# A change to a kernel

A Trainium2 kernel in raw Bass. Each change is traced through the code before it is run; then its result is given, and at the end why.

## The inputs

From the reference program:

~~~python
D_MODEL = 1024
BATCH = 1
SEQ = 512
DEPTH = 2
DEC_BATCH = 8
DEC_SEQ = 8
PAST_LEN = 4096
PAGE_SIZE = 128
N_EVEN = (DEPTH + 1) // 2
N_ODD = DEPTH // 2
CONV_A_DIM = D_MODEL // 2
CONV_A_W = 3
DN_HEADS = 4
DN_HEAD_DIM = (D_MODEL // 2) // DN_HEADS
DN_DIM = DN_HEADS * DN_HEAD_DIM
DN_CONV_W = 4
DN_CHUNK = 64
EVEN_IN = 3 * CONV_A_DIM + 4 * DN_DIM + 2 * DN_HEADS
RET_HEADS = 8
RET_QK_DIM = D_MODEL // RET_HEADS
RET_V_DIM = 2 * D_MODEL // RET_HEADS
RET_CHUNK = 64
ODD_IN = 2 * D_MODEL + 4 * D_MODEL
ROPE_BASE = 10000.0
D_FF = ((-(-8 * D_MODEL // 3) + 255) // 256) * 256
EPS = 1e-6
GN_EPS = 1e-5
kernel_name = "hybrid_conv_deltanet_retention_step"
F32 = jnp.float32
_drawn_inputs = setup_inputs
def setup_inputs(seed: int = 0) -> dict:
    key = jax.random.key(seed)
    ks = jax.random.split(key, 32)
    nrm = lambda k, shape, s: jax.random.normal(k, shape, F32) * s
    dt = jnp.exp(jax.random.uniform(ks[10], (N_EVEN, DN_HEADS), F32, np.log(1e-3), np.log(1e-1)))
    return {
        "x_prompt": nrm(ks[0], (BATCH, SEQ, D_MODEL), 1.0),
        "x_sample": nrm(ks[1], (DEC_BATCH, DEC_SEQ, D_MODEL), 1.0),
        "state_conv_a": nrm(ks[2], (N_EVEN, DEC_BATCH, CONV_A_W - 1, CONV_A_DIM), 1.0),
        "state_conv_qkv": nrm(ks[3], (N_EVEN, DEC_BATCH, DN_CONV_W - 1, 3 * DN_DIM), 1.0),
        "state_delta": nrm(ks[4], (N_EVEN, DEC_BATCH, DN_HEADS, DN_HEAD_DIM, DN_HEAD_DIM), 0.1),
        "state_ret": nrm(ks[5], (N_ODD, DEC_BATCH, RET_HEADS, RET_QK_DIM, RET_V_DIM), 1.0),
        "norm_mix": 1.0 + nrm(ks[6], (DEPTH, D_MODEL), 0.02),
        "norm_ffn": 1.0 + nrm(ks[7], (DEPTH, D_MODEL), 0.02),
        "final_norm": 1.0 + nrm(ks[8], (D_MODEL,), 0.02),
        "even_w_in": nrm(ks[9], (N_EVEN, D_MODEL, EVEN_IN), D_MODEL ** -0.5),
        "even_conv_a": nrm(ks[11], (N_EVEN, CONV_A_W, CONV_A_DIM), CONV_A_W ** -0.5),
        "even_conv_qkv": nrm(ks[12], (N_EVEN, DN_CONV_W, 3 * DN_DIM), DN_CONV_W ** -0.5),
        "even_a_log": jnp.log(jax.random.uniform(ks[13], (N_EVEN, DN_HEADS), F32, 1.0, 16.0)),
        "even_dt_bias": dt + jnp.log(-jnp.expm1(-dt)),
        "even_dn_norm": 1.0 + nrm(ks[14], (N_EVEN, DN_HEAD_DIM), 0.02),
        "even_w_out": nrm(ks[15], (N_EVEN, D_MODEL, D_MODEL), D_MODEL ** -0.5),
        "odd_w_in": nrm(ks[16], (N_ODD, D_MODEL, ODD_IN), D_MODEL ** -0.5),
        "odd_gn_g": 1.0 + nrm(ks[17], (N_ODD, 2 * D_MODEL), 0.02),
        "odd_gn_b": nrm(ks[18], (N_ODD, 2 * D_MODEL), 0.02),
        "odd_w_out": nrm(ks[19], (N_ODD, 2 * D_MODEL, D_MODEL), (2 * D_MODEL) ** -0.5),
        "ffn_w_gate": nrm(ks[20], (DEPTH, D_MODEL, D_FF), D_MODEL ** -0.5),
        "ffn_w_up": nrm(ks[21], (DEPTH, D_MODEL, D_FF), D_MODEL ** -0.5),
        "ffn_w_down": nrm(ks[22], (DEPTH, D_FF, D_MODEL), D_FF ** -0.5),
    }
def setup_inputs(seed=0):
    import zlib
    import numpy as np
    out = dict(_drawn_inputs(seed))
    spreads = {}
    factors = {'norm_ffn': 3.006,
     'final_norm': 2.991,
     'even_dn_norm': 6.645,
     'odd_gn_g': 6.752,
     'odd_gn_b': 6.799}
    for name, (base, spread) in spreads.items():
        noise = np.random.default_rng([zlib.crc32(name.encode()), seed]).standard_normal(out[name].shape)
        drawn = base * np.exp(spread * noise) if base else spread * noise
        out[name] = __import__('jax').numpy.asarray(drawn.astype(out[name].dtype))
    for name, factor in factors.items():
        out[name] = (out[name] * factor).astype(out[name].dtype)
    return out
~~~

## The kernel

This version passes the check below. Parts that the changes do not touch are left out, as marked.

~~~python
from contextlib import ExitStack
import numpy as np
import concourse.bass as bass
from concourse import mybir
F32 = mybir.dt.float32
F32R = mybir.dt.float32r
ALU = mybir.AluOpType
ACT = mybir.ActivationFunctionType
ds = bass.ds
P = 128
D = 1024
KT = D // P
TP = 512
NB, LS = 8, 8
TS = NB * LS
T = TP + TS
HALF = T // 2
FIRST_TOKENS = HALF
NC = TP // P
CA = D // 2
DN_H, DN_D = 4, 128
RET_H, RET_V = 8, 256
# ... lines 23 to 27 left out
WA, WQ = 3, 4
# ... lines 29 to 163 left out
class Steps:
    def __init__(self, sem, names):
        self.sem, self.names, self.at = sem, names, 0
    def done(self, ins, name):
        assert self.names[self.at % len(self.names)] == name, (name, self.names[self.at % len(self.names)])
        self.at += 1
        ins.then_inc(self.sem, 1)
    def wait(self, eng, i, name):
        eng.wait_ge(self.sem, i * len(self.names) + self.names.index(name) + 1)
MASKS = (1, 2, 4, 8, 16, 32, 64)
SQUARE = 32
SPREAD = P // 4
def constants():
    j, i = np.arange(P)[:, None], np.arange(P)[None, :]
    same = (j // LS == i // LS)[:TS, :TS]
    def spread_rows(a):
        rows = np.zeros((P, a.shape[1]))
# ... lines 181 to 184 left out
    ident, ones = (i == j), np.ones((P, P))
# ... lines 186 to 213 left out
ROWS_1 = 72
COL_CONV_A, COL_CONV_Q, COL_DN = ROWS_1, ROWS_1 + WA * 4, ROWS_1 + WA * 4 + WQ * 12
ROWS_2 = WA * 4 + WQ * 12 + 1
# ... lines 217 to 238 left out
def build(nc, x_prompt, x_sample, state_conv_a, state_conv_qkv, state_delta, state_ret, norm_mix, norm_ffn,
# ... lines 240 to 245 left out
    with ctx:
        def sb(stack, name, shape, dt=F32):
            return stack.enter_context(nc.sbuf_tensor(name, [P] + shape, dt))
        def sem(name):
            return ctx.enter_context(nc.semaphore(name))
        x = sb(ctx, "x", [KT, T])
        xn_hi = sb(ctx, "xn_hi", [KT, T], F32R)
# ... lines 253 to 258 left out
        cols = sb(ctx, "cols", [ROWS_1 + ROWS_2])
        eps = sb(ctx, "eps", [2])
        dtb, nega = sb(ctx, "dtb", [DN_H]), sb(ctx, "nega", [DN_H])
        spare = sb(ctx, "spare", [RAW_LAG + 2])
        n_sq, n_ss, n_rs = sb(ctx, "n_sq", [2, T]), sb(ctx, "n_ss", [T]), sb(ctx, "n_rs", [T])
        ident, ones, block = every[:, 0:P], every[:, P:2 * P], every[:, 2 * P:2 * P + NB]
        gather, pair = every[:, 2 * P + NB:2 * P + NB + TS], every[:, 2 * P + NB + TS:]
        y_rs = sb(ctx, "y_rs", [NC + 1])
        out_a, out_q = sb(ctx, "out_a", [4, 2 + 2 * NB]), sb(ctx, "out_q", [3, 4, 3 + 3 * NB])
        acc = ctx.enter_context(nc.psum_tensor("acc", [P, 2, 2, 512], F32))
        mx = ctx.enter_context(nc.psum_tensor("mx", [P, 4, 512], F32))
        with ExitStack() as m:
            n_xf = sb(m, "n_xf", [4, T])
            x_in = sb(m, "x_in", [NC + 1, D])
            rows_1 = sb(m, "rows_1", [P])
            rows_2 = sb(m, "rows_2", [P])
            rows_a = sb(m, "rows_a", [CA])
            rows_q = sb(m, "rows_q", [3 * CA])
        with ExitStack() as m:
# ... lines 278 to 303 left out
            ce = sb(m, "ce", [2 * P + 2 * TS + len(MASKS) * P])
# ... lines 305 to 347 left out
            both = sb(m, "both", [T])
            orv = sb(m, "orv", [T])
            oyh = sb(m, "oyh", [2, T], F32R)
            oyl = sb(m, "oyl", [2, T], F32R)
# ... lines 352 to 359 stand in the diff
        w_ready = sem("w_ready")
        multiplied = sem("multiplied")
# ... lines 362 to 367 stand in the diff
        q_lo = [sem("norm_lo_even"), sem("norm_lo_odd")]
        q_low = sem("norm_lo_late")
        f_raw = [sem(f"ffn_raw_in_{s}") for s in range(4)]
        f_hi, f_mul, f_x = sem("ffn_w_hi"), sem("ffn_multiplied"), sem("ffn_x_added")
        f_low = [sem("ffn_w_lo_gpsimd"), sem("ffn_w_lo_vector")]
        f_part = sem("ffn_x_part")
        s_sum, r_dve, r_act, r_h, p_dve, p_act, t_dve, t_act, t_pool = (Steps(sem("ffn_" + n), N) for n, N in (
            ("sums", SUMS), ("round_vector", ROUND_DVE), ("round_scalar", ROUND_ACT), ("round_hidden", ROUND_H), ("plain_vector", PLAIN_DVE),
            ("plain_scalar", PLAIN_ACT), ("t_vector", T_DVE), ("t_scalar", T_ACT), ("t_gpsimd", T_POOL)))
        state_in, state_free = sem("state_in"), sem("state_sent")
        ret_in, ret_free = sem("ret_in"), sem("ret_sent")
        rows_turned, rows_copied, rows_sent = sem("rows_turned"), sem("rows_copied"), sem("rows_sent")
        y_norm, y_turned, y_sent = sem("y_scaled"), sem("y_turned"), [sem("y_sent_0"), sem("y_sent_1")]
        y_row_v, y_row_s = sem("y_rows_by_vector"), sem("y_rows_by_scalar")
        e_pe, e_act, e_dve, e_pool = (Steps(sem("even_" + n), N) for n, N in (
            ("tensor", E_PE), ("scalar", E_ACT), ("vector", E_DVE), ("gpsimd", E_POOL)))
        a_pe, a_act, a_dve = (Steps(sem("gates_" + n), N) for n, N in (
            ("tensor", A_PE), ("scalar", A_ACT), ("vector", A_DVE)))
        o_pe, o_act, o_dve, o_pool = (Steps(sem("odd_" + n), N) for n, N in (
            ("tensor", O_PE), ("scalar", O_ACT), ("vector", O_DVE), ("gpsimd", O_POOL)))
        rotary = Steps(sem("odd_rotary"), ROTARY)
# ... lines 389 to 394 stand in the diff
            return ((acc[:, p, 0, 512 - FIRST_TOKENS:512], slice(0, FIRST_TOKENS)),
# ... lines 396 to 404 left out
        def emptied(eng, phase, i, n):
            eng.wait_ge(drained[plan.pair(phase, n)], plan.drained(phase, i, n) + 1)
# ... lines 407 to 410 left out
        def each_chunk(a):
            return a.unsqueeze(1).to_broadcast([P, NC, P])
# ... lines 413 to 418 left out
        O_K, O_Q, O_UNITS = D, 0, (2 * D, 2 * D + P, 4 * D, 4 * D + P)
        def load(sp, phase, i, j, dst, src, slots=1):
# ... lines 421 to 423 left out
            sp.dma_start(dst(raw[:, s, :]), src).then_inc(raw_in[s], 16)
# ... lines 425 to 428 left out
        def split_hi(act, phase, i, j, n=KT, again=False, first=False):
# ... lines 430 to 433 left out
            nc.scalar.activation(w_hi[:, d, 0:n * P], raw[:, s, 0:n * P], ACT.Copy).then_inc(hi_ready, 1)
# ... lines 435 to 447 left out
        def unit(pe, phase, i, j, a=0, b=KT, wait_norm=None, wait_late=None):
# ... lines 449 to 452 left out
            for k in range(a, b):
                hi, lo = w_hi[:, d, k * P:(k + 1) * P], w_lo[:, d, k * P:(k + 1) * P]
                if wait_late is not None:
                    pe.wait_ge(q_hi, wait_late * KT + k + 1)
# ... lines 457 to 460 left out
                pe.wait_ge(q_hi, wait_norm * KT + k + 1)
                for n, (w, mv) in enumerate(((hi, xn_hi), (lo, xn_hi), (hi, xn_lo))):
                    if mv is xn_lo:
                        pe.wait_ge(q_lo[k % 2], (wait_norm * KT + k) // 2 + 1)
# ... lines 465 to 473 left out
        def late_units(pe, norm, one, other):
            unit(pe, one[0], 0, one[1], 0, KT - 2, wait_late=norm)
            norm_sum(pe, norm)
# ... lines 477 to 492 left out
                    ins.then_inc(multiplied, 1)
# ... lines 494 to 500 stand in the diff
                pe.wait_ge(q_ss, ADDED[k] + first)
                for h in range(2):
                    ins = nc.tensor.matmul(mx[:, h, 0:HALF], ones, n_ss[:, h * HALF:(h + 1) * HALF], start=True,
                                           stop=first == KT)
# ... lines 505 to 511 stand in the diff
                ins.then_inc(q_sum if t == KT - 1 else q_ss, 1)
        LN_EXP, SILU = "natural_log_exp_and_others", "silu_and_others"
        def load_table(name):
            nc.scalar.preload_act_table_set(name)
        def square(act, k, t):
            if k in NORM_AFTER:
                emptied(act, *NORM_AFTER[k](t))
            else:
                act.wait_ge(f_x, feed.added(k // 2 - 1, len(WIDTHS) - 1, t))
            if t >= 2:
                act.wait_ge(q_ss, ADDED[k] + t - 1)
            nc.scalar.activation(n_sq[:, t % 2, :], x[:, t, :], ACT.Square).then_inc(q_sq, 1)
        def gain(k, t):
            return cols[:, COL_NORM[k] + t:COL_NORM[k] + t + 1]
        def square_and_scale(act, k, t):
            square(act, k, t)
            nc.scalar.activation(xn_hi[:, t, :], x[:, t, :], ACT.Copy, scale=gain(k, t)).then_inc(q_hi, 1)
        def square_and_weigh(act, k, t):
            square(act, k, t)
            nc.scalar.activation(x[:, t, :], x[:, t, :], ACT.Copy, scale=gain(k, t)).then_inc(y_norm, 1)
        def y_bank(c):
            return acc[:, c - 2, :, :] if c in (2, 3) else mx[:, 2:4, :] if c == 1 else mx[:, 0:2, :]
        def late_low(dve, k, t):
            dve.wait_ge(q_hi, k * KT + t + 1)
# ... lines 536 to 555 stand in the diff
                pool.wait_ge(q_ss, ADDED[k] + t)
                nc.gpsimd.tensor_tensor(n_ss[:, :], n_ss[:, :], n_sq[:, t % 2, :], ALU.add).then_inc(q_ss, 1)
        def low_part(eng, k, t):
            eng.wait_ge(q_hi, k * KT + t + 1)
# ... lines 560 to 582 stand in the diff
            dst = x[:, m, :] if isinstance(m, int) else x[:, m, :].rearrange("p a n -> p (a n)")
            nc.vector.tensor_tensor(dst, pair_view(p), dst, ALU.add).then_inc(drained[p], 1)
# ... lines 585 to 619 left out
        def operand_hi(act, layer, op):
# ... lines 621 to 626 left out
            nc.scalar.activation(ring_hi[:, feed.slot(layer, op), 0:src.shape[1]], src, ACT.Copy).then_inc(f_hi, 1)
# ... lines 628 to 647 left out
        def raw_given_back(sp, layer, m, c=len(WIDTHS) - 1):
# ... lines 649 to 688 left out
        def ffn_tensor(pe, layer):
# ... lines 690 to 694 left out
            def plain(op, unit_, half, low=None):
                r = take(op)
                for j in range(KT // 2):
                    t = half * KT // 2 + j
                    if low is not None:
                        if t == KT - 2:
                            norm_sum(pe, k)
                        pe.wait_ge(q_hi, k * KT + t + 1)
# ... lines 703 to 814 left out
        def ffn_scalar(act, layer, finish):
# ... lines 816 to 819 left out
            def gain_all(t):
                ins = nc.scalar.activation((xg_a, xg_b)[t // 4][:, t % 4, :], x[:, t, :], ACT.Copy, scale=gain(k, t))
                if t % 4 == 3:
                    t_act.done(ins, ("xa", "xb")[t // 4])
            for t in range(KT):
# ... lines 825 to 828 left out
                if t == 3:
                    if layer == 0:
                        act.wait_ge(state_free, 32 * DN_H + 1)
                    else:
                        act.wait_ge(ret_free, 32 * RET_H + 1)
# ... lines 834 to 840 stand in the diff
                waits.wait(act, now, before)
                steps.done(nc.scalar.activation(f_g[:, n, :], f_g[:, n, :], ACT.Silu), name)
            def h_high(steps, waits, now, t, name, before):
                waits.wait(act, now, before)
                steps.done(nc.scalar.activation(h_hi[:, t, :], h_raw[:, t, :], ACT.Copy), name)
            def t_high(which):
                t_dve.wait(act, layer, "T2" if which == 1 else f"T{which}")
                t_act.done(nc.scalar.activation(t_hi[:, which - 1], t_raw[:, which - 1], ACT.Copy),
# ... lines 849 to 865 left out
            def in_round(key):
# ... lines 867 to 870 left out
                if name[:2] == "P1":
                    r_act.done(nc.scalar.activation(acc[:, b, 1, 0:HALF], acc[:, b, 0, 512 - HALF:512], ACT.Copy),
# ... lines 873 to 941 left out
        def ffn_vector(dve, layer):
# ... lines 943 to 977 left out
            t_act.wait(dve, layer, "xb")
# ... lines 979 to 985 stand in the diff
            t_low(2)
# ... lines 987 to 993 left out
            plain(nc.vector.tensor_tensor(f_g[:, 1, :], pair_view(0), n_rs[:, :], ALU.mult), "fg1")
# ... lines 995 to 1038 left out
            def add_to_x(c, m):
                n = (layer * len(WIDTHS) + c) * KT + m + 1
                multiplied_by(dve, layer, feed.down(c, m, 1))
                nc.vector.tensor_tensor(f_g[:, m % 2, :], pair_view(m % 2), n_rs[:, :], ALU.mult).then_inc(f_part, 1)
# ... lines 1043 to 1104 left out
        def odd_scalar(act, phase, i, h, last=False):
# ... lines 1106 to 1141 left out
            o_act.done(nc.scalar.activation(halves(orv[:, :]), mx[:, 2:4, 0:HALF], ACT.Ln, bias=eps[:, 1:2],
                                            scale=1.0 / RET_V), "oln")
# ... lines 1144 to 1152 left out
            for d in range(2):
                o_dve.wait(act, h, f"y{d}")
                o_act.done(nc.scalar.activation(oyh[:, d, :], of[:, d, :], ACT.Copy), f"yh{d}")
            if last:
                for op in range(2):
                    operand_hi(act, 1, op)
                load_table(LN_EXP)
# ... lines 1160 to 1183 left out
        def first_rotary(dve):
            nc.vector.memset(rk[:, TP:], 0.0).then_inc(ret_free, 1)
# ... lines 1186 to 1192 stand in the diff
            dve.wait_ge(s_co, 17)
            dve.wait_ge(s_rqs, 1)
            for n in range(6):
                if n % 3 == 0:
                    emptied(dve, "odd_kq", 0, n // 3)
                turn_step(dve, 0, n)
        def odd_vector(dve, phase, i, h, last=False):
# ... lines 1200 to 1202 left out
            def values(j):
                p = plan.pair(phase, j)
                dve.wait_ge(multiplied, plan.summed(phase, i, j))
                nc.vector.tensor_tensor(va[:, j, 0:TP], pair_view(p)[:, 0:TP], n_rs[:, 0:TP], ALU.mult)
                nc.vector.tensor_tensor(spread(va[:, j, TP:]), pairs(pair_view(p)[:, TP:T]), pairs(n_rs[:, TP:T]),
                                        ALU.mult).then_inc(drained[p], 1)
            def gate_in(d):
                p = plan.pair(phase, 2 + d)
                dve.wait_ge(multiplied, plan.summed(phase, i, 2 + d))
                nc.vector.tensor_tensor(gs[:, d, :], pair_view(p), n_rs[:, :], ALU.mult).then_inc(drained[p], 1)
            nc.vector.tensor_copy(gnw[:, 0, :], cols[:, COL_GN_G:COL_GN_G + 16].rearrange("p (h g) -> p h g", g=2)
                                  [:, ds(h, 1), :].rearrange("p a g -> p (a g)"))
            nc.vector.tensor_copy(gnw[:, 1, :], cols[:, COL_GN_B:COL_GN_B + 16].rearrange("p (h g) -> p h g", g=2)
# ... lines 1216 to 1298 left out
        def copy_conv_rows(p):
            for n in (2 * p, 2 * p + 1):
                nc.scalar.wait_ge(rows_turned, n + 1)
                r = 2 + 2 * NB if n == 0 else 3 + 3 * NB
                nc.scalar.activation(out_rows[0:r, n, :], acc[0:r, p, n % 2, :], ACT.Copy).then_inc(rows_copied, 1)
        def odd_tensor(pe, phase, i, h, last=False):
# ... lines 1305 to 1384 left out
            for r in range(2):
                for j in range(4):
                    rows = slice(j * SPREAD, (j + 1) * SPREAD)
# ... lines 1388 to 1399 left out
        def odd_gpsimd(pool, phase, i, h, last=False):
# ... lines 1401 to 1403 left out
            o_pool.done(nc.gpsimd.tensor_tensor(kdm[:, :, :], kdt[:, NC, :].unsqueeze(1).to_broadcast([P, 2, P]),
                                                pair.unsqueeze(2).to_broadcast([P, 2, P]), ALU.mult), "kdm")
# ... lines 1406 to 1421 left out
                    operand_lo(pool, 1, op)
# ... lines 1423 to 1430 stand in the diff
                     else src.rearrange("(k p) -> k p", p=P))
                sp.dma_start(rows_1[at:at + a.shape[0], :], a).then_inc(s_par, 16)
                at += a.shape[0]
            at = 0
            for src in (even_conv_a, even_conv_qkv, even_dn_norm):
                a = (src[0].rearrange("w (k p) -> (w k) p", p=P) if len(src.shape) == 3 else src)
                sp.dma_start(rows_2[at:at + a.shape[0], :], a).then_inc(s_par, 16)
                at += a.shape[0]
# ... lines 1439 to 1447 stand in the diff
            def even_head(phase, i, h, last=False):
                for j, col in enumerate(E_UNITS):
# ... lines 1450 to 1469 left out
            def odd_head(phase, i, h, last=False):
                for j, col in enumerate(O_UNITS):
# ... lines 1472 to 1480 left out
                for j in range(2):
                    load(sp, phase, i, PLAIN[phase] + j, two_rows, w_oo.rearrange("(r g p) n -> r p g n", g=2, p=P)
# ... lines 1483 to 1488 stand in the diff
            for layer in range(2):
# ... lines 1490 to 1500 left out
            for c in range(NC + 1):
# ... lines 1502 to 1505 left out
                dst = y_prompt[0, c * P:(c + 1) * P, :] if c < NC else y_sample.rearrange("b t d -> (b t) d")
                n = P if c < NC else TS
                sp.dma_start(dst, y_out[0:n, c, :]).then_inc(y_sent[c % 2], 16)
# ... lines 1509 to 1513 left out
        def evacuate_conv(act, phase, i, n, buf):
            p = plan.pair(phase, n)
            act.wait_ge(multiplied, plan.summed(phase, i, n))
            nc.scalar.activation(buf[:, WQ - 1:SQ], pair_view(p)[:, 0:TP], ACT.Copy)
            nc.scalar.activation(sample_pad(buf, WQ - 1, PADQ)[:, :, WQ - 1:], seqs(pair_view(p)[:, TP:T]),
                                 ACT.Copy).then_inc(drained[p], 1)
        def even_scalar(act, phase, i, h, last=False):
            def inverse_root(name, bank, scale):
                e_act.done(nc.scalar.activation(halves(std[:, :]), mx[:, bank:bank + 2, 0:HALF], ACT.Ln,
                                                bias=eps[:, 0:1], scale=scale), name + "_ln")
# ... lines 1524 to 1532 left out
            e_pe.wait(act, h, "rows")
# ... lines 1534 to 1583 left out
            load_table(LN_EXP)
            emptied(act, phase, i, 4)
            e_act.done(nc.scalar.activation(yh[:, 0, :], ca1[:, 0:T], ACT.Copy), "yah")
            for c in range(NC):
                e_pe.wait(act, h, f"u{c}")
                e_act.done(nc.scalar.activation(uu[:, :], mx[:, 1, 256:384], ACT.Copy), f"uu{c}")
                if c == 2:
                    e_pe.wait(act, h, "us")
                    e_act.done(nc.scalar.activation(us_[0:TS, :], mx[0:TS, 2, P:2 * P], ACT.Copy), "us_")
# ... lines 1593 to 1600 left out
            e_act.done(nc.scalar.activation(sq[:, :], oT[:, :], ACT.Square), "o_sq")
# ... lines 1602 to 1604 left out
            e_act.done(nc.scalar.activation(yh[:, 1, :], yf[:, :], ACT.Copy), "ybh")
# ... lines 1606 to 1611 left out
            act.dma_start(delta_p[0, 0][ds(h, 1)].rearrange("a k v -> k (a v)"), s_p[:, :]).then_inc(state_free, 16)
            if not last:
# ... lines 1614 to 1630 stand in the diff
            evacuate_conv(act, "even_kq", 0, 0, cbuf)
            a_dve.wait(act, 0, "ad")
            a_act.done(nc.scalar.activation(g_ab[:, :, :], g_ab[:, :, :], ACT.Abs), "abs")
            a_act.wait(act, 0, "abs")
            a_act.done(nc.scalar.activation(g_ab[:, :, :], g_ab[:, :, :], ACT.Exp, scale=-1.0), "exp")
            act.wait_ge(s_gp, 32)
            a_act.done(nc.scalar.activation(nega[:, :], nega[:, :], ACT.Exp), "nega")
            a_act.wait(act, 0, "exp")
            a_act.done(nc.scalar.activation(g_ab[:, :, :], g_ab[:, :, :], ACT.Ln, bias=1.0), "ln")
            a_act.done(nc.scalar.activation(g_beta[:, :, :], gate[:, :, DN_H:2 * DN_H], ACT.Sigmoid), "beta")
            a_pe.wait(act, 0, "gcum")
            nc.scalar.activation(kdec[:, 0:NC, :], mx[:, 3, 0:NC * DN_H].rearrange("p (c h) -> p c h", h=DN_H),
                                 ACT.Exp)
            a_act.done(nc.scalar.activation(kdec[0:TS, NC, :], mx[0:TS, 3, 16:16 + DN_H], ACT.Exp), "kdec")
            evacuate_conv(act, "even_kq", 0, 1, cbq)
            with act.Fori(0, DN_H - 1) as i:
                even_scalar(act, "even", i, i)
# ... lines 1648 to 1668 stand in the diff
                nc.scalar.activation(y_out[0:n, c, :].rearrange("p (a n) -> p a n", a=2), y_bank(c)[0:n], ACT.Copy,
                                     scale=y_rs[0:n, c:c + 1]).then_inc(y_row_s, 1)
        def even_vector(dve, phase, i, h, last=False):
# ... lines 1672 to 1695 left out
            def beta_of(a, b, n):
                return bh[:, a:b].unsqueeze(2).to_broadcast([P, b - a, n])
            def beta_of_sample(n):
                return bh[0:TS, NC:NC + 1].to_broadcast([TS, n])
# ... lines 1700 to 1817 left out
            step(nc.vector.tensor_tensor(s_s[:, :, :], s_s[:, :, :],
                                         seqs(eg[:, TP:T])[:, :, LS - 1:LS].to_broadcast([P, NB, P]), ALU.mult), "s_dec")
            e_act.wait(dve, h, "o_inv")
            step(nc.vector.scalar_tensor_tensor(out=yf[:, :], in0=oT[:, :], scalar=cols[:, COL_DN:COL_DN + 1],
                                                in1=std[:, :], op0=ALU.mult, op1=ALU.mult), "on")
            emptied(dve, phase, i, 1)
# ... lines 1824 to 1836 left out
                    late_low(dve, 1, t)
        @block_.vector
# ... lines 1839 to 1857 stand in the diff
            step(nc.vector.memset(gate[:, :, :], 0.0), "zero")
            a_pe.wait(dve, 0, "ab_t")
            nc.vector.tensor_copy(gate[:, 0:NC, :], chunks(mx[:, 0, :])[:, :, P - 8:P])
            step(nc.vector.tensor_copy(gate[0:TS, NC, :], mx[0:TS, 1, P - 8:P]), "gate")
            dve.wait_ge(s_gp, 32)
            step(nc.vector.tensor_tensor(g_sp[:, :, :], gate[:, :, 0:DN_H],
                                         dtb[:, :].unsqueeze(1).to_broadcast([P, NC + 1, DN_H]), ALU.add), "sum")
# ... lines 1865 to 1868 left out
            step(nc.vector.tensor_scalar(nega[:, :], nega[:, :], -1.0, None, ALU.mult), "neg")
            step(nc.vector.tensor_tensor(g_g[:, :, :], g_rl[:, :, :],
                                         nega[:, :].unsqueeze(1).to_broadcast([P, NC + 1, DN_H]), ALU.mult), "g")
# ... lines 1872 to 1890 left out
            odd_vector(dve, "odd_end", 0, RET_H - 1, last=True)
# ... lines 1892 to 1898 stand in the diff
                                        y_rs[:, c:c + 1], None, ALU.mult).then_inc(y_row_v, 1)
        def even_tensor(pe, phase, i, h, last=False):
# ... lines 1901 to 1966 left out
            e_act.wait(pe, h, "q_sq")
# ... lines 1968 to 2025 left out
            if last:
                emptied(pe, phase, i, 3)
# ... lines 2028 to 2032 left out
            for half in range(2):
                rows = slice(half * TS // 2, (half + 1) * TS // 2)
                ins = mm(mx[:, 2 + half, :], kd[rows, NC, :], um[rows, 4 * half:4 * half + 4, :])
# ... lines 2036 to 2044 left out
        def _(pe):
            pe.wait_ge(s_zero, 1)
# ... lines 2047 to 2064 stand in the diff
                n = 2 * NB
                nc.tensor.transpose(mx[:, 1, t * n:(t + 1) * n], rows_a[0:n, t * P:(t + 1) * P], ident[0:n, 0:n])
            for t in range(12):
# ... lines 2068 to 2078 stand in the diff
            unit(pe, "even_kq", 0, 1, 1, 6)
            a_dve.wait(pe, 0, "g")
            pe.wait_ge(s_ce, 16)
# ... lines 2082 to 2097 left out
            def turn(c, first, last):
                n = P if c < NC else TS
                for t in range(first, last):
                    pe.wait_ge(y_norm, t + 1)
                    ins = nc.tensor.transpose(y_bank(c)[0:n, t // 4, (t % 4) * P:(t % 4 + 1) * P],
                                              x[:, t, c * P:c * P + n], ident)
                return ins
            for c in range(3):
                if c == 2:
# ... lines 2107 to 2113 stand in the diff
                ins = nc.tensor.matmul(acc[0:n, 1, 0, c:c + 1], n_sq[:, (KT - 1) % 2, c * P:c * P + n], ones[:, 0:1],
                                       start=False, stop=True)
# ... lines 2116 to 2122 stand in the diff
        def even_gpsimd(pool, phase, i, h, last=False):
# ... lines 2124 to 2139 left out
            nc.gpsimd.tensor_tensor(chunks(dm[:, 0:TP]), chunks(gr[:, 0:TP]),
                                    gcum[:, 0:NC, ds(h, 1)].to_broadcast([P, NC, P]), ALU.subtract)
            step(nc.gpsimd.tensor_tensor(dm[:, TP:T], gr[:, TP:T],
                                         gcum[:, NC, ds(h, 1)].to_broadcast([P, TS]), ALU.subtract), "df")
# ... lines 2144 to 2164 left out
            e_pool.done(nc.gpsimd.tensor_tensor(um[0:TS, :, :], us_[0:TS, :].unsqueeze(1).to_broadcast([TS, NB, P]),
                                                block[0:TS, :].unsqueeze(2).to_broadcast([TS, NB, P]), ALU.mult), "um")
# ... lines 2167 to 2173 left out
        def _(pool):
            for n, free in enumerate((w_ready,) * RAW_LAG + (state_free,)):
# ... lines 2176 to 2183 stand in the diff
                even_gpsimd(pool, "even", i, i)
            even_gpsimd(pool, "even_end", 0, DN_H - 1, last=True)
# ... lines 2186 to 2190 left out
_INS = ["x_prompt", "x_sample", "state_conv_a", "state_conv_qkv", "state_delta", "state_ret", "norm_mix", "norm_ffn",
        "final_norm", "even_w_in", "even_conv_a", "even_conv_qkv", "even_a_log", "even_dt_bias", "even_dn_norm",
        "even_w_out", "odd_w_in", "odd_gn_g", "odd_gn_b", "odd_w_out", "ffn_w_gate", "ffn_w_up", "ffn_w_down"]
_OUTS = [(1, TP, D), (NB, LS, D), (1, 1, WA - 1, CA), (1, 1, WQ - 1, 3 * CA), (1, 1, DN_H, DN_D, DN_D),
         (1, 1, RET_H, P, RET_V), (1, NB, WA - 1, CA), (1, NB, WQ - 1, 3 * CA), (1, NB, DN_H, DN_D, DN_D),
         (1, NB, RET_H, P, RET_V)]
def kernel(**inputs):
# ... lines 2198 to 2207 left out
    for n, shape in enumerate(_OUTS):
# ... lines 2209 to 2211 left out
    return tuple(r.results[0][f"out_{n}"] for n in range(len(_OUTS)))
~~~

## The check

Each version is built for the chip and then run in the instruction-level simulator with its race detector on. The run must end, and the outputs must be finite and agree with the reference within bounds. A version can fail by a data race, a semaphore race, a deadlock, NaN or inf, wrong values, a read of memory that it has not written, or a refusal by the build. The simulator fills memory that was never written with NaN and refuses most reads of bytes that still belong to an earlier tile.

## Change 1, to the kernel above

~~~diff
--- before.py
+++ after.py
@@ -352,8 +352,8 @@
         with ExitStack() as m:
             y_pad = sb(m, "y_pad", [5 * T])
             y_out = sb(m, "y_out", [NC + 1, D])
-        s_every, s_in, s_par, s_a, s_q, s_gp, s_ce = (sem(n) for n in (
-            "every_in", "x_in_landed", "rows_in", "rows_a_in", "rows_q_in", "gate_params_in", "even_consts_in"))
+        s_every, s_par, s_a, s_q, s_gp, s_ce = (sem(n) for n in (
+            "every_in", "rows_in", "rows_a_in", "rows_q_in", "gate_params_in", "even_consts_in"))
         s_co, s_ch = sem("odd_consts_in"), sem("head_decays_in")
         raw_in = [sem(f"raw_in_{s}") for s in range(4)]
         hi_ready = sem("w_hi_ready")
@@ -362,6 +362,9 @@
         drained = [sem("drained_0"), sem("drained_1")]
         s_setup_t, s_setup_c = sem("setup_transposed"), sem("setup_copied")
         s_eps = sem("constants_set")
+        s_x = [sem(f"x_chunk_{c}_landed") for c in range(NC + 1)]
+        s_rows_t, s_cols = sem("norm_rows_transposed"), sem("gains_set")
+        x_sq, x_ln, x_rs, x_wide = sem("x_squares"), sem("x_logs"), sem("x_roots"), sem("x_roots_by_token")
         s_zero = sem("zeros_set")
         q_sq, q_ss, q_sum, q_std, q_rs, q_xf, q_hi = (sem("norm_" + n) for n in (
             "squared", "added", "summed", "log", "inverse", "scaled", "hi"))
@@ -389,6 +392,7 @@
         s_rqs, s_gate = sem("rqs_zero"), sem("odd_gate_1")
         block_ = ctx.enter_context(nc.Block())
         zeros = xn_hi[:, :, :].rearrange("p k n -> p (k n)")[:, 0:512]
+        x_junk = n_xf[:, :, :].rearrange("p k n -> p (k n)")[:, 0:2 * D].rearrange("p (k n) -> p k n", k=2)
         def pair_view(p):
             return acc[:, p, :, :].rearrange("p a n -> p (a n)")[:, 512 - FIRST_TOKENS:512 - FIRST_TOKENS + T]
         def parts(p):
@@ -494,7 +498,7 @@
         NORM_AFTER = {0: lambda m: ("x", 0, m), 1: lambda m: ("even_end", 0, PLAIN["even_end"] + m),
                       3: lambda m: ("odd_end", 0, PLAIN["odd_end"] + m)}
         POOLED = (0, KT, KT, KT, KT - 1)
-        ADDED = (0, KT - 1, 2 * KT - 1, 3 * KT - 1, 4 * KT - 1)
+        ADDED = (0, 0, KT, 2 * KT, 3 * KT)
         def norm_sum(pe, k):
             first = POOLED[k]
             if first:
@@ -505,7 +509,7 @@
                 if first == KT:
                     ins.then_inc(q_sum, 1)
             for t in range(first, KT):
-                pe.wait_ge(q_sq, k * KT + t + 1)
+                pe.wait_ge(q_sq, (k - 1) * KT + t + 1)
                 for h in range(2):
                     ins = nc.tensor.matmul(mx[:, h, 0:HALF], ones, n_sq[:, t % 2, h * HALF:(h + 1) * HALF],
                                            start=t == 0, stop=t == KT - 1)
@@ -536,20 +540,14 @@
             nc.vector.scalar_tensor_tensor(out=xn_lo[:, t, :], in0=x[:, t, :], scalar=gain(k, t),
                                            in1=xn_hi[:, t, :].bitcast(F32), op0=ALU.mult,
                                            op1=ALU.subtract).then_inc(q_low, 1)
-        def norm_scalar(act, k, late=False):
-            if not late:
-                load_table(LN_EXP)
-            act.wait_ge(q_sum, k + 1)
+        def norm_scalar(act, k):
+            act.wait_ge(q_sum, k)
             nc.scalar.activation(halves(n_rs[:, :]), mx[:, 0:2, 0:HALF], ACT.Ln, bias=eps[:, 0:1],
                                  scale=1.0 / D).then_inc(q_std, 1)
-            act.wait_ge(q_std, k + 1)
+            act.wait_ge(q_std, k)
             nc.scalar.activation(n_rs[:, :], n_rs[:, :], ACT.Exp, scale=-0.5).then_inc(q_rs, 1)
-            if not late:
-                for t in range(KT):
-                    act.wait_ge(q_xf, k * KT + t + 1)
-                    nc.scalar.activation(xn_hi[:, t, :], n_xf[:, t % 4, :], ACT.Copy).then_inc(q_hi, 1)
         def add_square(pool, k, t):
-            pool.wait_ge(q_sq, k * KT + t + 1)
+            pool.wait_ge(q_sq, (k - 1) * KT + t + 1)
             if t == 0:
                 nc.gpsimd.tensor_copy(n_ss[:, :], n_sq[:, 0, :]).then_inc(q_ss, 1)
             else:
@@ -560,23 +558,17 @@
             engine = nc.gpsimd if t % 2 else nc.vector
             engine.tensor_tensor(xn_lo[:, t, :], n_xf[:, t % 4, :], xn_hi[:, t, :].bitcast(F32),
                                  ALU.subtract).then_inc(q_lo[t % 2], 1)
-        def norm_gpsimd(pool, k):
-            for t in range(1, KT, 2):
-                low_part(pool, k, t)
-        def norm_vector(dve, k, last=False):
-            dve.wait_ge(q_rs, k + 1)
-            for t in range(KT):
-                if not last and t >= 4:
-                    dve.wait_ge(q_lo[t % 2], (k * KT + t - 4) // 2 + 1)
-                dst = yT[:, t, :] if last else n_xf[:, t % 4, :]
-                nc.vector.scalar_tensor_tensor(out=dst, in0=x[:, t, :], scalar=gain(k, t), in1=n_rs[:, :], op0=ALU.mult,
-                                               op1=ALU.mult).then_inc(y_norm if last else q_xf, 1)
-                if not last and t % 2 == 1:
-                    low_part(dve, k, t - 1)
-            if not last:
-                dve.wait_ge(q_xf, (k + 1) * KT)
-                for n in range(2):
-                    dve.wait_ge(q_lo[n], (k + 1) * KT // 2)
+        def x_scaled(dve, t):
+            emptied(dve, "x", 0, t)
+            if t >= 4:
+                dve.wait_ge(q_lo[t % 2], (t - 4) // 2 + 1)
+            nc.vector.scalar_tensor_tensor(out=n_xf[:, t % 4, 0:TP], in0=x[:, t, 0:TP], scalar=gain(0, t),
+                                           in1=mx[:, 3, :], op0=ALU.mult, op1=ALU.mult)
+            nc.vector.scalar_tensor_tensor(out=n_xf[:, t % 4, TP:T], in0=x[:, t, TP:T], scalar=gain(0, t),
+                                           in1=mx[:, 0, TP - TS:TP], op0=ALU.mult, op1=ALU.mult).then_inc(q_xf, 1)
+        def x_high(act, t):
+            act.wait_ge(q_xf, t + 1)
+            nc.scalar.activation(xn_hi[:, t, :], n_xf[:, t % 4, :], ACT.Copy).then_inc(q_hi, 1)
         def add_to_x(dve, phase, i, n, m):
             p = plan.pair(phase, n)
             dve.wait_ge(multiplied, plan.summed(phase, i, n))
@@ -834,7 +826,7 @@
                         act.wait_ge(rows_sent, 16 * 8)
                 for done in ((), (), (), (0,), (1, 2), (3, 4), (5, 6), (7,))[t]:
                     gain_all(done)
-            norm_scalar(act, k, late=True)
+            norm_scalar(act, k)
             load_table(SILU)
             operand_hi(act, layer, 6)
             def silu(steps, waits, now, n, name, before):
@@ -979,7 +971,7 @@
             t_step(nc.vector.tensor_tensor(T3, n2(xg_b), n2(xg_a), ALU.subtract), "T3")
             t_step(nc.vector.tensor_tensor(T2, n2(xg_b), T1, ALU.subtract), "T2")
             t_step(nc.vector.tensor_tensor(T4, n1(xg_b), T2, ALU.subtract), "T4")
-            dve.wait_ge(q_rs, k + 1)
+            dve.wait_ge(q_rs, k)
             multiplied_by(dve, layer, 1)
             plain(nc.vector.tensor_tensor(f_g[:, 0, :], pair_view(0), n_rs[:, :], ALU.mult), "fg0")
             t_low(3)
@@ -1186,7 +1178,7 @@
             nc.vector.memset(va[:, :, TP:], 0.0)
             nc.vector.memset(rqs[:, :, :], 0.0).then_inc(s_rqs, 1)
             dve.wait_ge(s_co, 16)
-            dve.wait_ge(q_rs, 3)
+            dve.wait_ge(q_rs, 2)
             for n in range(2):
                 ins = nc.vector.tensor_tensor(co[:, n, :], co[:, n, :], n_rs[:, :], ALU.mult)
             ins.then_inc(s_co, 1)
@@ -1423,8 +1415,9 @@
         @block_.sync
         def _(sp):
             sp.dma_start(every[:, :], c_every).then_inc(s_every, 16)
-            sp.dma_start(x_in[:, 0:NC, :], x_prompt[0].rearrange("(c p) d -> p c d", p=P)).then_inc(s_in, 16)
-            sp.dma_start(x_in[0:TS, NC, :], x_sample.rearrange("b t d -> (b t) d")).then_inc(s_in, 16)
+            sp.dma_start(x_in[0:TS, NC, :], x_sample.rearrange("b t d -> (b t) d")).then_inc(s_x[NC], 16)
+            for c in range(NC):
+                sp.dma_start(x_in[:, c, :], x_prompt[0, c * P:(c + 1) * P, :]).then_inc(s_x[c], 16)
             at = 0
             for src in (norm_mix, norm_ffn, final_norm, odd_gn_g, odd_gn_b):
                 a = (src.rearrange("l (k p) -> (l k) p", p=P) if len(src.shape) == 2
@@ -1439,9 +1432,6 @@
             load(sp, "ab", 0, 0, by_kt(), wcol(w_e, EVEN_IN - P))
             sp.dma_start(rows_a[0:2 * NB, :], state_conv_a[0].rearrange("b w c -> (b w) c")).then_inc(s_a, 16)
             sp.dma_start(rows_q[0:3 * NB, :], state_conv_qkv[0].rearrange("b w c -> (b w) c")).then_inc(s_q, 16)
-            sp.dma_start(ce[:, :], c_even).then_inc(s_ce, 16)
-            sp.dma_start(dtb[:, :], even_dt_bias[0].partition_broadcast(P)).then_inc(s_gp, 16)
-            sp.dma_start(nega[:, :], even_a_log[0].partition_broadcast(P)).then_inc(s_gp, 16)
             def even_rows(phase, i, j, h):
                 load(sp, phase, i, PLAIN[phase] + j, two_rows, w_eo.rearrange("(g r p) n -> r p g n", g=2, p=P)
                      [ds(h, 1), :, :, j * 512:(j + 1) * 512].rearrange("a p g n -> p (a g) n"))
@@ -1483,6 +1473,9 @@
                          [ds(h, 1), :, :, j * 512:(j + 1) * 512].rearrange("a p g n -> p (a g) n"))
             load(sp, "even_kq", 0, 0, by_kt(), wcol(w_e, E_K))
             load(sp, "even_kq", 0, 1, by_kt(), wcol(w_e, E_Q))
+            sp.dma_start(ce[:, :], c_even).then_inc(s_ce, 16)
+            sp.dma_start(dtb[:, :], even_dt_bias[0].partition_broadcast(P)).then_inc(s_gp, 16)
+            sp.dma_start(nega[:, :], even_a_log[0].partition_broadcast(P)).then_inc(s_gp, 16)
             with sp.Fori(0, DN_H - 1) as i:
                 even_head("even", i, i)
             even_head("even_end", 0, DN_H - 1, last=True)
@@ -1614,17 +1607,36 @@
                 ahead(split_hi, act, phase, i, 9)
         @block_.scalar
         def _(act):
-            for t in range(1, KT, 2):
+            def x_tile(t):
                 act.wait_ge(multiplied, plan.summed("x", 0, t))
                 nc.scalar.activation(x[:, t, 0:TP], acc[:, 1, 0, :], ACT.Copy)
                 nc.scalar.activation(x[:, t, TP:T], acc[:, 1, 1, 0:TS], ACT.Copy).then_inc(drained[1], 1)
+            load_table(LN_EXP)
             act.wait_ge(s_eps, 1)
+            for n, c in enumerate((NC,) + tuple(range(NC))):
+                rows = TS if c == NC else P
+                act.wait_ge(s_x[c], 16)
+                if n >= 2:
+                    act.wait_ge(x_sq, n - 1)
+                nc.scalar.activation(x_junk[0:rows, n % 2, :], x_in[0:rows, c, :], ACT.Square,
+                                     accum_out=y_rs[0:rows, c:c + 1]).then_inc(x_sq, 1)
+            act.wait_ge(x_sq, NC + 1)
+            nc.scalar.activation(y_rs[:, :], y_rs[:, :], ACT.Ln, bias=eps[:, 0:1], scale=1.0 / D).then_inc(x_ln, 1)
+            act.wait_ge(x_ln, 1)
+            nc.scalar.activation(y_rs[:, :], y_rs[:, :], ACT.Exp, scale=-0.5).then_inc(x_rs, 1)
+            x_tile(1)
             split_hi(act, "ab", 0, 0)
+            x_tile(3)
+            x_tile(5)
+            x_high(act, 0)
+            x_tile(7)
+            x_high(act, 1)
             split_hi(act, "even_kq", 0, 0)
+            x_high(act, 2)
+            x_high(act, 3)
             split_hi(act, "even_kq", 0, 1)
-            for t in range(KT):
-                square(act, 0, t)
-            norm_scalar(act, 0)
+            for t in range(4, KT):
+                x_high(act, t)
             act.wait_ge(multiplied, plan.summed("ab", 0, 0))
             nc.scalar.activation(yf[:, :], pair_view(1), ACT.Copy).then_inc(drained[1], 1)
             split_hi(act, "even", 0, 0)
@@ -1648,21 +1660,21 @@
             even_scalar(act, "even_end", 0, DN_H - 1, last=True)
             ffn_scalar(act, 0, square_and_scale)
             act.dma_start(co[:, :, :], c_odd.rearrange("p (a n) -> p a n", a=2)).then_inc(s_co, 16)
-            norm_scalar(act, 2, late=True)
+            norm_scalar(act, 2)
             evacuate_odd(act, "odd_kq", 0, 0, ka, kb, P ** -0.5)
             evacuate_odd(act, "odd_kq", 0, 1, qa, qb, 1.0)
             with act.Fori(0, RET_H - 1) as i:
                 odd_scalar(act, "odd", i, i)
             odd_scalar(act, "odd_end", 0, RET_H - 1, last=True)
             ffn_scalar(act, 1, square_and_weigh)
-            act.wait_ge(q_sum, 5)
+            act.wait_ge(q_sum, 4)
             nc.scalar.activation(y_rs[:, 0:NC], acc[:, 1, 0, 0:NC], ACT.Ln, bias=eps[:, 0:1], scale=1.0 / D)
             nc.scalar.activation(y_rs[0:TS, NC:NC + 1], acc[0:TS, 1, 0, NC:NC + 1], ACT.Ln, bias=eps[0:TS, 0:1],
                                  scale=1.0 / D).then_inc(q_std, 1)
-            act.wait_ge(q_std, 5)
+            act.wait_ge(q_std, 4)
             nc.scalar.activation(y_rs[:, 0:NC], y_rs[:, 0:NC], ACT.Exp, scale=-0.5)
             nc.scalar.activation(y_rs[0:TS, NC:NC + 1], y_rs[0:TS, NC:NC + 1], ACT.Exp, scale=-0.5).then_inc(q_rs, 1)
-            act.wait_ge(q_rs, 5)
+            act.wait_ge(q_rs, 4)
             for c in (1, 3, NC):
                 act.wait_ge(y_turned, c + 1)
                 n = P if c < NC else TS
@@ -1839,19 +1851,41 @@
         def _(dve):
             nc.vector.memset(w_hi[:, 0, 0:P].bitcast(F32), 0.0)
             nc.vector.memset(zeros.bitcast(F32), 0.0).then_inc(s_zero, 1)
+            nc.vector.memset(y_rs[:, :], float(D))
             nc.vector.memset(eps[:, 0:1], EPS)
             nc.vector.memset(eps[:, 1:2], GN_EPS).then_inc(s_eps, 1)
-            for t in range(0, KT, 2):
+            def x_tile(t):
                 dve.wait_ge(multiplied, plan.summed("x", 0, t))
                 nc.vector.tensor_copy(x[:, t, 0:TP], acc[:, 0, 0, :])
                 nc.vector.tensor_copy(x[:, t, TP:T], acc[:, 0, 1, 0:TS]).then_inc(drained[0], 1)
+            x_tile(0)
+            x_tile(2)
+            dve.wait_ge(s_rows_t, 1)
+            nc.vector.tensor_copy(cols[:, :], mx[:, 0, 0:ROWS_1 + ROWS_2]).then_inc(s_cols, 1)
+            dve.wait_ge(s_cols, 1)
+            dve.wait_ge(x_wide, 1)
+            x_scaled(dve, 0)
+            x_tile(4)
+            x_scaled(dve, 1)
+            x_tile(6)
+            low_part(dve, 0, 0)
+            x_scaled(dve, 2)
+            x_scaled(dve, 3)
+            low_part(dve, 0, 2)
+            x_scaled(dve, 4)
+            x_scaled(dve, 5)
+            low_part(dve, 0, 4)
+            x_scaled(dve, 6)
+            x_scaled(dve, 7)
+            low_part(dve, 0, 6)
             dve.wait_ge(s_setup_t, 1)
-            nc.vector.tensor_copy(cols[:, :], mx[:, 0, 0:ROWS_1 + ROWS_2])
             nc.vector.tensor_copy(pre_a[:, :, :].rearrange("p t n -> p (t n)"), mx[:, 1, 0:4 * 2 * NB])
             nc.vector.tensor_copy(pre_q[:, :, :, :].rearrange("p k t n -> p (k t n)"), mx[:, 2, 0:12 * 3 * NB])\
                 .then_inc(s_setup_c, 1)
             dve.wait_ge(s_setup_c, 1)
-            norm_vector(dve, 0)
+            dve.wait_ge(q_xf, KT)
+            for n in range(2):
+                dve.wait_ge(q_lo[n], KT // 2)
             def step(ins, name):
                 a_dve.done(ins, name)
                 a_dve.wait(dve, 0, name)
@@ -1892,7 +1926,7 @@
             dve.wait_ge(ret_free, 32 * RET_H + 1)
             dve.wait_ge(rows_sent, 16 * 8)
             ffn_vector(dve, 1)
-            dve.wait_ge(q_rs, 5)
+            dve.wait_ge(q_rs, 4)
             for c in (0, 2):
                 dve.wait_ge(y_turned, c + 1)
                 nc.vector.tensor_scalar(y_out[:, c, :].rearrange("p (a n) -> p a n", a=2), y_bank(c),
@@ -2047,18 +2081,27 @@
             for n, width in enumerate((HALF,) * 16 + (512,) * 8 + (P,) * 8 + (320,) * 8 + (256,) * 8):
                 nc.tensor.matmul(mx[:, n % 4, 0:width], w_hi[:, 0, 0:P], zeros[:, 0:width], start=True, stop=True)
             pe.wait_ge(s_every, 16)
-            pe.wait_ge(s_in, 32)
+            for c in range(NC + 1):
+                pe.wait_ge(s_x[c], 16)
             for t in range(KT):
                 p = t % 2
+                if t == 4:
+                    pe.wait_ge(s_par, 16 * 8)
+                    nc.tensor.transpose(mx[:, 0, 0:ROWS_1], rows_1[0:ROWS_1, :], ident[0:ROWS_1, 0:ROWS_1])
+                    nc.tensor.transpose(mx[:, 0, ROWS_1:ROWS_1 + ROWS_2], rows_2[0:ROWS_2, :],
+                                        ident[0:ROWS_2, 0:ROWS_2]).then_inc(s_rows_t, 1)
+                    pe.wait_ge(x_rs, 1)
+                    for c in range(NC):
+                        nc.tensor.matmul(mx[:, 3, c * P:(c + 1) * P], y_rs[:, c:c + 1].to_broadcast([P, P]), ident,
+                                         start=True, stop=True)
+                    nc.tensor.matmul(mx[:, 0, TP - TS:TP], y_rs[0:TS, NC:NC + 1].to_broadcast([TS, P]),
+                                     ident[0:TS, 0:TS], start=True, stop=True).then_inc(x_wide, 1)
                 if t >= 2:
                     pe.wait_ge(drained[p], plan.drained("x", 0, t))
                 for c in range(NC):
                     nc.tensor.transpose(acc[:, p, 0, c * P:(c + 1) * P], x_in[:, c, t * P:(t + 1) * P], ident)
                 nc.tensor.transpose(acc[:, p, 1, 0:TS], x_in[0:TS, NC, t * P:(t + 1) * P], ident[0:TS, 0:TS])\
                     .then_inc(multiplied, 1)
-            pe.wait_ge(s_par, 16 * 8)
-            nc.tensor.transpose(mx[:, 0, 0:ROWS_1], rows_1[0:ROWS_1, :], ident[0:ROWS_1, 0:ROWS_1])
-            nc.tensor.transpose(mx[:, 0, ROWS_1:ROWS_1 + ROWS_2], rows_2[0:ROWS_2, :], ident[0:ROWS_2, 0:ROWS_2])
             pe.wait_ge(s_a, 16)
             pe.wait_ge(s_q, 16)
             for t in range(4):
@@ -2068,11 +2111,10 @@
                 n = 3 * NB
                 ins = nc.tensor.transpose(mx[:, 2, t * n:(t + 1) * n], rows_q[0:n, t * P:(t + 1) * P], ident[0:n, 0:n])
             ins.then_inc(s_setup_t, 1)
-            pe.wait_ge(s_setup_c, 1)
-            norm_sum(pe, 0)
             two_units(pe, 0, ("ab", 0), ("even_kq", 0))
             unit(pe, "even_kq", 0, 1, 0, 1)
             emptied(pe, "ab", 0, 0)
+            pe.wait_ge(s_setup_c, 1)
             for c in range(NC):
                 nc.tensor.transpose(mx[:, 0, c * P:(c + 1) * P], yf[:, c * P:(c + 1) * P], ident)
             a_pe.done(nc.tensor.transpose(mx[0:TS, 1, 0:P], yf[:, TP:T], ident), "ab_t")
@@ -2107,7 +2149,7 @@
                     pe.wait_ge(f_x, feed.added(1, len(WIDTHS) - 1, KT - 2))
                 turn(c, 0, KT - 1)
             pe.wait_ge(q_ss, ADDED[4] + KT - 1)
-            pe.wait_ge(q_sq, 5 * KT)
+            pe.wait_ge(q_sq, 4 * KT)
             for c in range(NC + 1):
                 n = P if c < NC else TS
                 nc.tensor.matmul(acc[0:n, 1, 0, c:c + 1], n_ss[:, c * P:c * P + n], ones[:, 0:1], start=True, stop=False)
@@ -2116,7 +2158,7 @@
             ins.then_inc(q_sum, 1)
             for c in range(3):
                 turn(c, KT - 1, KT).then_inc(y_turned, 1)
-            pe.wait_ge(q_std, 5)
+            pe.wait_ge(q_std, 4)
             turn(3, 0, KT).then_inc(y_turned, 1)
             pe.wait_ge(y_row_v, 1)
             turn(NC, 0, KT).then_inc(y_turned, 1)
@@ -2176,8 +2218,11 @@
                 nc.gpsimd.memset(spare[:, n:n + 1], 0.0).then_inc(free, 1)
             split_lo(pool, "ab", 0, 0)
             split_lo(pool, "even_kq", 0, 0)
+            low_part(pool, 0, 1)
+            low_part(pool, 0, 3)
             split_lo(pool, "even_kq", 0, 1)
-            norm_gpsimd(pool, 0)
+            low_part(pool, 0, 5)
+            low_part(pool, 0, 7)
             split_lo(pool, "even", 0, 0)
             pool.wait_ge(s_ce, 16)
             with pool.Fori(0, DN_H - 1) as i:
~~~

### Trace

1. The hunks in order.
   - `s_in` is replaced by `s_x[0..NC]`. New semaphores are `s_rows_t`, `s_cols`, `x_sq`, `x_ln`, `x_rs` and `x_wide`.
   - `x_junk` is a view of `n_xf`.
   - `ADDED` and the `q_sq`, `q_sum`, `q_std` and `q_rs` thresholds lose norm 0.
   - `norm_vector` and `norm_gpsimd` go. `x_scaled`, reading `mx[:, 3, :]` and `mx[:, 0, 448:512]`, and `x_high` come.
   - Sync loads x by chunk, and moves `ce`, `dtb` and `nega` behind the `even_kq` loads.
   - Scalar squares the rows of `x_in` into `y_rs`, then interleaves tiles, splits and `x_high`.
   - Vector sets `y_rs`, copies `cols` early and interleaves `x_scaled` with `low_part`.
   - Tensor turns the parameter rows and broadcasts `y_rs` at `t == 4`. It waits on `s_setup_c` later.
   - GpSimd interleaves `low_part` with `split_lo`.

2. Renumbering. Old norm 0 gave 7 `q_ss` increments, because `POOLED[0]` is 0. With those gone and 8 from each of norms 1 to 3, the starts are 0, 8, 16 and 24, matching `ADDED = (0, 0, KT, 2 * KT, 3 * KT)`. `q_sq` ends at 4·8 = 32, matching `4 * KT`. `q_sum`, `q_std` and `q_rs` reach 1, 2, 3 and 4 for norms 1 to 4. `q_hi` and `q_lo` still receive 8 and 4+4 from norm 0, so their `k * KT` forms stand. The printed counts agree.

3. Does `x_junk` collide? It spans 2048 of 2304 floats. Slot n%2 at n = 2 waits `x_sq` ≥ 1, at n = 3 ≥ 2, at n = 4 ≥ 3, so the previous square into that slot is complete. Vector first writes `n_xf` after `x_wide`, which follows `x_rs`, `x_ln` and all five squares. Closed.

4. Are all bytes of `y_rs` written before the whole-tile `Ln`? `accum_out` covers 128 rows of columns 0..3 and 64 rows of column 4. The other 64 rows hold 1024 from the memset, ordered by `s_eps`. Their log is near 0, so they stay finite. Closed.

5. Broadcast values. `lhsT` is one column of `y_rs` repeated 128 times and the moving operand is `ident`, so out[m, n] = y_rs[n]. Chunks 0..3 fill bank 3 columns 0..511, and the sample tokens fill bank 0 columns 448..511. `x_scaled` uses these with `x` in SBUF and only one PSUM input, which the Trainium skill's PSUM page allows.

6. Can the start deadlock? Tensor does t = 0, 1; t = 2 needs Vector's tile 0; t = 3 needs Scalar's tile 1, which stands after the squares and `x_rs`, none needing Tensor. At t = 4 it needs only parameter rows and `x_rs`. Vector passes `s_rows_t` and `x_wide`, scales 0, copies tile 4, scales 1, copies tile 6, then needs `q_hi` ≥ 1. Scalar gives that after tiles 3 and 5. Tile 5 needs only tile 3 drained, so it arrives.

7. Reuse of `n_xf` slots. `x_scaled(4)` waits `q_lo[0]` ≥ 1, given by `low_part(0)` after `q_hi` ≥ 1. `x_scaled(5)` waits `q_lo[1]` ≥ 1, from GpSimd tile 1. `x_scaled(6)` and `x_scaled(7)` wait for 2. GpSimd's tile 1 stands after `split_lo` of `ab` and `even_kq` 0, whose high halves Scalar makes before `x_high(2)`. Scalar's third split precedes tiles 4..7; the old code also completed three splits before its norm, so free slots for three are established. The last waits are 4 and 4. No cycle.

8. Moved loads. `ce` and the gate parameters still have `s_ce` and `s_gp` waits before use. The two loads ahead of them do not depend on those semaphores. The `w_hi[:, 0]` rewrite by `split_hi` for `even_kq` 0 follows tile 1's `multiplied` wait, hence the warm-up matmuls. Nothing found there.

9. PSUM at `t == 4`. Tensor writes `mx[:, 0, 0:72]`, then `mx[:, 0, 72:133]` with `.then_inc(s_rows_t, 1)`. Vector waits `s_rows_t` and runs `tensor_copy(cols[:, :], mx[:, 0, 0:ROWS_1 + ROWS_2])`. Tensor next waits `x_rs`, writes bank 3 four times, then writes `mx[:, 0, TP - TS:TP]`. The question is whether that last write is ordered after Vector's read of bank 0.
   - `x_rs` comes from Scalar, whose chain is `s_eps`, `s_x`, `x_sq` and `x_ln`. None follows the `cols` copy.
   - `s_cols` is raised by the copy, yet the only wait on it is Vector's own.
   - Tensor's later `drained` waits come after this matmul, and `s_setup_c` much later.

   Nothing orders the pair. The columns 0..132 and 448..511 are disjoint, but both accesses cover all four quadrants of bank 0. The Trainium skill's PSUM page says that a TensorE write and a VectorE read of one bank and quadrant collide even at disjoint columns, and that guarding must be by bank.

10. How near are they in time? Tensor reached t = 4 only after Scalar's tile 1, so `x_rs` is already 1. Only four small fp32 matmuls separate `s_rows_t` from the bank 0 write. The copy has 133 elements and probably finishes first, but this is timing and not a dependency.

11. Other bank sharing. While Vector reads banks 0 and 3 in `x_scaled`, Tensor writes banks 1 and 2 for `rows_a` and `rows_q`. The later write of `mx[:, 0, ...]` from `yf` waits on `s_setup_c`, raised after all eight `x_scaled` calls. Those are ordered.

12. Weighing. Counts, values and slot reuse hold in the printed lines, and no hang appears. The one open pair is the `cols` copy from bank 0 against the sample broadcast into bank 0. An ordering-based detector that works by bank would report it on every schedule; one that looks only at bytes or actual overlap could let it go. The forecast is a data race of the PSUM bank kind.

Verdict before the run: it fails with a data race (chance of passing: 38 in 100).

### Result

The version failed with a data race.

~~~text
PsumBankConflict: PSUM bank conflict (core 0): DVE READ(mx) and the earlier PE WRITE(mx) both use PSUM bank 4, partitions 0-31, and nothing orders them: the earlier instruction is PE instruction #75 and engine DVE is only synchronized with PE instructions through #70.
Prior Instruction I-6272 :  PE Matmult out=[dt.float32@mx_set+448:[[2048, 128], [1, 64]]] in=[dt.float32@every_set:[[330, 64], [1, 64]], dt.float32@y_rs_set+4:[[5, 64], [0, 128]]] start_tensor_calc=True stop_tensor_calc=True tile_size=(64, 128) tile_position=(0, 0)  update:S[x_roots_by_token]++1
Current Instruction I-3409 : DVE TensorCopy wait:S[norm_rows_transposed]>=1 out=[dt.float32@cols_set:[[133, 128], [1, 133]]] in=[dt.float32@mx_set:[[2048, 128], [1, 133]]]  update:S[gains_set]++1
~~~

## Trying a fix

Step 9 found this pair: PE #75, the sample broadcast at `mx_set+448`, against the DVE copy of 133 columns into `cols`. DVE knows PE only through #70, the `s_rows_t` transpose. Tensor must wait on `s_cols` before re-entering bank 0; its bank 3 writes need no such wait.

~~~diff
--- before.py
+++ after.py
@@ -2095,4 +2095,5 @@
                         nc.tensor.matmul(mx[:, 3, c * P:(c + 1) * P], y_rs[:, c:c + 1].to_broadcast([P, P]), ident,
                                          start=True, stop=True)
+                    pe.wait_ge(s_cols, 1)
                     nc.tensor.matmul(mx[:, 0, TP - TS:TP], y_rs[0:TS, NC:NC + 1].to_broadcast([TS, P]),
                                      ident[0:TS, 0:TS], start=True, stop=True).then_inc(x_wide, 1)
~~~

The copy raises `s_cols` once, on completion, so the broadcast into bank 0 now follows its read. Vector reaches the copy after tiles 0 and 2 and `s_rows_t`, all supplied before the new wait, so no cycle forms. Counts and space are unchanged. The remaining risk is a second fault that the first hid, perhaps in slot reuse or in lines left out; the printed orderings elsewhere appear closed. Chance of passing: 83 in 100.

The patched version passed the check.

The pass confirms that one wait on `s_cols` orders the pair and closes no cycle in the simulator; the patched version was not run on a chip. It cures the fault and leaves change 1 whole. It gives up only the overlap of the copy with the sample broadcast and what Tensor issues after it. The wait could also stand before the four bank 3 matmuls, but would then hold those back without need.

## Why change 1 failed

The rule that decides is in the Trainium skill's PSUM page: two engines are kept apart by bank and quadrant, not by address, so disjoint columns do not help. In the passing kernel Tensor waited on `s_setup_c`, raised after the `cols` copy, before `norm_sum(pe, 0)` wrote that bank.

On a chip (not run) the two may coincide, since Vector may still be copying tile 2. The page gives `PSUM_COLLISION`, status 1004 and wrong read data for such an overlap.

The trace in hindsight. The forecast was right, and step 9 decided it by testing `x_rs`, `s_cols`, `drained` and `s_setup_c` in turn.

Step 10 guessed that the copy "probably finishes first"; the message lists the PE write as the earlier instruction and the DVE read as the current one. Step 6 said that Tensor at t = 4 "needs only parameter rows and `x_rs`"; it also waits on `drained[0]` for tile 2, which Vector copies before it needs `x_wide`, so the step's conclusion stands.

Step 12 left open whether a check looks only at bytes; the result settles that it goes by bank. The patched version's pass supports the counts of step 2 and the absence of a hang in steps 6 and 7. The slot reasoning of step 7 rested partly on left-out lines of `split_hi` and `load`.

To carry over. When a change places a new matmul output in unused columns of a PSUM bank, check that the write is ordered against every other engine's read or write of that bank and quadrant. A producer's semaphore that starts the read does not order the producer's later writes after it.
